# A change to a kernel

A Trainium2 kernel in Tile. Each change is traced through the code before it is run; then its result is given, and at the end why.

## The inputs

From the reference program:

~~~python
D_MODEL = 1024
BATCH = 1
SEQ = 2048
DEPTH = 1
HG_HEADS = 4
HG_KDIM = 128
HG_VDIM = 128
HG_WIDTH = HG_HEADS * HG_KDIM
CHUNK = 32
LRU_WIDTH = 512
LRU_BLOCKS = 8
LRU_BLOCK_DIM = LRU_WIDTH // LRU_BLOCKS
CONV_WIDTH = 4
LRU_C = 8.0
D_MIX = HG_WIDTH + LRU_WIDTH
D_IN = 4 * HG_WIDTH + 2 * LRU_WIDTH
D_FF = -(-8 * D_MODEL // (3 * 256)) * 256
EPS = 1e-6
kernel_name = 'hybrid_hgrn2_rglru_parallel_heads'
_drawn_inputs = setup_inputs
def setup_inputs(seed: int = 0) -> dict:
    key = jax.random.key(seed)
    ks = jax.random.split(key, 20)
    f32 = jnp.float32
    nrm = lambda k, shape, scale: (jax.random.normal(k, shape, f32) * scale)
    s_lru = jax.random.uniform(ks[12], (DEPTH, LRU_WIDTH), f32, 0.9, 0.999) ** (1.0 / LRU_C)
    return {
        'x': nrm(ks[0], (BATCH, SEQ, D_MODEL), 1.0),
        'mix_norm_w': 1.0 + nrm(ks[1], (DEPTH, D_MODEL), 0.02),
        'w_in': nrm(ks[2], (DEPTH, D_MODEL, D_IN), D_MODEL ** -0.5),
        'hg_lb': nrm(ks[3], (DEPTH + 1, HG_WIDTH), 0.5),
        'hg_norm_w': 1.0 + nrm(ks[4], (DEPTH, HG_VDIM), 0.02),
        'conv_w': nrm(ks[5], (DEPTH, CONV_WIDTH, LRU_WIDTH), CONV_WIDTH ** -0.5),
        'conv_b': nrm(ks[6], (DEPTH, LRU_WIDTH), 0.02),
        'lru_wa': nrm(ks[7], (DEPTH, LRU_BLOCKS, LRU_BLOCK_DIM, LRU_BLOCK_DIM), LRU_BLOCK_DIM ** -0.5),
        'lru_ba': nrm(ks[8], (DEPTH, LRU_WIDTH), 0.02),
        'lru_wx': nrm(ks[9], (DEPTH, LRU_BLOCKS, LRU_BLOCK_DIM, LRU_BLOCK_DIM), LRU_BLOCK_DIM ** -0.5),
        'lru_bx': nrm(ks[10], (DEPTH, LRU_WIDTH), 0.02),
        'lru_a': jnp.log(s_lru) - jnp.log1p(-s_lru),
        'w_out': nrm(ks[11], (DEPTH, D_MIX, D_MODEL), D_MIX ** -0.5),
        'ffn_norm_w': 1.0 + nrm(ks[13], (DEPTH, D_MODEL), 0.02),
        'w_gate_up': nrm(ks[14], (DEPTH, D_MODEL, 2 * D_FF), D_MODEL ** -0.5),
        'w_down': nrm(ks[15], (DEPTH, D_FF, D_MODEL), D_FF ** -0.5),
        'final_norm_w': 1.0 + nrm(ks[16], (D_MODEL,), 0.02),
    }
def setup_inputs(seed=0):
    import zlib
    import numpy as np
    out = dict(_drawn_inputs(seed))
    spreads = {}
    factors = {'mix_norm_w': 3.557,
     'hg_norm_w': 6.789,
     'lru_ba': 29.469,
     'lru_bx': 26.912,
     'ffn_norm_w': 11.897,
     'final_norm_w': 8.159,
     'conv_b': 3.298}
    for name, (base, spread) in spreads.items():
        noise = np.random.default_rng([zlib.crc32(name.encode()), seed]).standard_normal(out[name].shape)
        drawn = base * np.exp(spread * noise) if base else spread * noise
        out[name] = __import__('jax').numpy.asarray(drawn.astype(out[name].dtype))
    for name, factor in factors.items():
        out[name] = (out[name] * factor).astype(out[name].dtype)
    return out
~~~

## The kernel

This version passes the check below. Parts that the changes do not touch are left out, as marked.

~~~python
from contextlib import ExitStack
import concourse.bass as bass
import concourse.tile as tile
from concourse import mybir
from concourse._compat import with_exitstack
from concourse.masks import make_identity
F32 = mybir.dt.float32
F32R = mybir.dt.float32r
AF = mybir.ActivationFunctionType
ALU = mybir.AluOpType
P = 128
SEQ = 2048
D = 1024
KT = D // P
HEADS = 4
NU = 4
DFF = 2816
NF = DFF // P
EPS = 1e-6
T = 1024
CW = 512
NC = T // CW
TPC = CW // P
NTT = T // P
SUB = 32
NPAIR = NF // 2
C_LB0, C_LB1, C_CONVW, C_CONVB, C_BA, C_BX, C_A, C_NW, C_HN = 0, 4, 8, 24, 28, 32, 36, 40, 48
N_COLS = 49
@with_exitstack
def hybrid_layer(ctx: ExitStack, tc: tile.TileContext, x, x_t, norm_w, cols, w_in, gate_w, w_out, w_gu, w_down, out):
    nc = tc.nc
    const = ctx.enter_context(tc.tile_pool(name="const", bufs=1))
    sb = ctx.enter_context(tc.tile_pool(name="sb", bufs=1))
    small = ctx.enter_context(tc.tile_pool(name="small", bufs=2))
    psp = ctx.enter_context(tc.tile_pool(name="ps", bufs=4, space=bass.MemoryType.PSUM))
    dram = ctx.enter_context(tc.tile_pool(name="dram", bufs=1, space=bass.MemoryType.DRAM))
    def f(t):
        return t.bitcast(F32)
    def page(nm, dt=F32):
        return sb.tile([P, CW], dt, tag="pg", name=nm, bufs=16)
    def xin(nm):
        return sb.tile([P, CW], F32, tag="xin", name=nm, bufs=4)
    def block(nm, dt=F32R):
        return sb.tile([P, 4, CW], dt, tag="bt", name=nm, bufs=14)
    def wslot(nm, shape=(P, D)):
        return sb.tile(list(shape), F32R, tag="w", name=nm, bufs=9)
    def rawt(nm, shape=(P, D)):
        return sb.tile(list(shape), F32, tag="raw", name=nm, bufs=3)
    def late(nm):
        return sb.tile([P, CW], F32, tag="late", name=nm, bufs=5)
    def bank(nm):
        return psp.tile([P, CW], F32, tag="mm", name=nm)
    def aux(nm):
        return psp.tile([P, CW], F32, tag="aux", name=nm)
    ident = const.tile([P, P], F32, name="ident")
    make_identity(nc, ident)
    mask = const.tile([P, CW], mybir.dt.bfloat16, name="mask")
# ... lines 58 to 60 left out
    for i in range(2):
        s = const.tile([P, TPC, P], F32, name=f"sct{i}")
        nc.gpsimd.memset(s, 0.0)
        sc_t.append(s)
    carry = const.tile([P, 2, HEADS, P], F32, name="carry")
    nc.gpsimd.memset(carry[:, 0], 0.0)
    hist = const.tile([P, NU, 3], F32, name="hist")
    nc.gpsimd.memset(hist, 0.0)
    hst = const.tile([P, NU], F32, name="hst")
    nc.gpsimd.memset(hst, 0.0)
    v = nc.vector
    ones = const.tile([P, 1], F32, name="ones")
    nc.gpsimd.memset(ones, 1.0)
    tinies = const.tile([P, 17, 4], F32, name="tinies")
    n4 = [0]
    def tiny():
        n4[0] += 1
        return tinies[:, n4[0] - 1, :]
    mhalf = tiny()
    nc.gpsimd.memset(mhalf, -0.5)
    par = const.tile([P, N_COLS], F32, name="par")
# ... lines 82 to 87 left out
        nc.scalar.copy(out=gwh, in_=graw)
# ... lines 89 to 119 left out
    class Stream:
        def __init__(self, specs):
            self.specs, self.made, self.next = specs, {}, 0
        def emit(self, i):
            src, nm = self.specs[i]
            raw = rawt("raw_" + nm)
            nc.sync.dma_start(out=raw, in_=src)
            hi, lo = wslot("whi_" + nm), wslot("wlo_" + nm)
            nc.scalar.copy(out=hi, in_=raw)
            v.tensor_tensor(out=lo, in0=raw, in1=f(hi), op=ALU.subtract)
            self.made[i] = (hi, lo)
        def take(self, n=1):
            res = []
            for i in range(self.next, self.next + n):
                if i not in self.made:
                    self.emit(i)
                res.append(self.made.pop(i))
            self.next += n
            return res
        def ahead(self, n):
            for i in range(self.next, min(self.next + n, len(self.specs))):
                if i not in self.made:
                    self.emit(i)
    specs = []
    for half in range(2):
# ... lines 145 to 149 left out
    ws = Stream(specs)
    def wvec(i, nm):
        t = rawt(nm)
        nc.sync.dma_start(out=t, in_=norm_w[i].partition_broadcast(P))
        return t
    def rstd_of(parts, nm):
        ss = small.tile([P, 4], F32, tag="ss", name="ss_" + nm, bufs=6)
        for i, p in enumerate(parts):
            junk = late("jk_%s_%d" % (nm, i))
            nc.scalar.activation(out=junk, in_=p, func=AF.Square, scale=1.0 / 32.0, accum_out=ss[:, i : i + 1])
        rs = ss[:, 2:3]
        v.scalar_tensor_tensor(out=rs, in0=ss[:, 0:1], scalar=EPS, in1=ss[:, 1:2], op0=ALU.add, op1=ALU.add)
        nc.gpsimd.tensor_tensor(out=rs, in0=rs, in1=mhalf[:, 0:1], op=ALU.pow)
        return rs
    def split(dst, src, scale=None):
        if scale is None:
            nc.scalar.copy(out=dst[0], in_=src)
            v.tensor_tensor(out=dst[1], in0=src, in1=f(dst[0]), op=ALU.subtract)
        else:
            nc.scalar.activation(out=dst[0], in_=src, func=AF.Copy, scale=scale)
            v.scalar_tensor_tensor(out=dst[1], in0=src, scalar=scale, in1=f(dst[0]), op0=ALU.mult, op1=ALU.subtract)
    def act_tile(nm):
        return [[block(f"{nm}_{s}{n}") for n in range(2)] for s in range(2)]
    def part(xt, s, k, ts=slice(0, CW)):
        return xt[s][k // 4][:, k % 4, ts]
    def transposed(tt, n, src, nm):
        ps = aux("tp_%s_%d" % (nm, n))
        for j in range(4):
            nc.tensor.transpose(out=ps[:, j * P : (j + 1) * P], in_=src[:, j * P : (j + 1) * P], identity=ident)
        return ps.rearrange("p (k t) -> p k t", t=P)
    def transpose_in(dst, tt, n, src, nm, scale=None):
        split([dst[s][n][:, :, tt * P : (tt + 1) * P] for s in range(2)], transposed(tt, n, src, nm), scale)
    def feat_mm(w, xt, nm):
        ps = bank(nm)
        whi, wlo = w
        for k in range(KT):
            hi, lo = part(xt, 0, k), part(xt, 1, k)
            ks = slice(k * P, (k + 1) * P)
            nc.tensor.matmul(ps, lhsT=whi[:, ks], rhs=hi, start=(k == 0), stop=False)
            nc.tensor.matmul(ps, lhsT=wlo[:, ks], rhs=hi, start=False, stop=False)
            nc.tensor.matmul(ps, lhsT=whi[:, ks], rhs=lo, start=False, stop=(k == KT - 1))
        return ps
    def tok_mm(w4, xt, tt, nm):
        ps = bank(nm)
        tsl = slice(tt * P, (tt + 1) * P)
        for k in range(KT):
            whi, wlo = w4[k // 2]
            ks = slice((k % 2) * CW, (k % 2 + 1) * CW)
            hi, lo = part(xt, 0, k, tsl), part(xt, 1, k, tsl)
            nc.tensor.matmul(ps, lhsT=hi, rhs=whi[:, ks], start=(k == 0), stop=False)
            nc.tensor.matmul(ps, lhsT=hi, rhs=wlo[:, ks], start=False, stop=False)
            nc.tensor.matmul(ps, lhsT=lo, rhs=whi[:, ks], start=False, stop=(k == KT - 1))
        return ps
    def hg_pre(h, psq, psf, nm):
# ... lines 204 to 219 left out
        def q5(t):
            return t.rearrange("p (n c h s) -> p n c h s", c=2, h=2, s=SUB)
        def ha(t):
            return t.rearrange("p (m h s) -> p m h s", h=2, s=SUB)
# ... lines 224 to 226 left out
        eB = small.tile([P, TPC, 4], F32, tag="eB", name="eB" + nm)
        v.tensor_copy(out=eB, in_=eb.rearrange("p (n j s) -> p n j s", j=4, s=SUB)[:, :, :, SUB - 1])
        G = small.tile([P, TPC, 4], F32, tag="G", name="G" + nm)
# ... lines 230 to 234 left out
        def bc(t, j, w):
            return t[:, :, j : j + 1].broadcast_to([P, TPC, w])
        QI, W = page("QI" + nm), page("W" + nm)
        qv, ev, nv, iv, wv = q5(sq), q5(eb), q5(nx), q5(QI), q5(W)
        X, Y, A, B = 0, 1, 0, 1
# ... lines 240 to 259 left out
    def hg_mid(h, c, st, vt, nm):
        hs = slice(h * P, (h + 1) * P)
# ... lines 262 to 291 left out
        S = late("S" + nm)
# ... lines 293 to 298 left out
    def hg_post(h, st, vt, nm):
        hs = slice(h * P, (h + 1) * P)
# ... lines 301 to 306 left out
        ss = small.tile([P, TPC], F32, tag="oss", name="oss" + nm)
# ... lines 308 to 316 left out
    def lru_pre(u, psx, psg, nm):
        xp = sb.tile([P, CW + 4], F32, tag="pg", name="xp" + nm, bufs=16)
        v.tensor_copy(out=xp[:, 0:3], in_=hist[:, u, :])
        nc.scalar.copy(out=xp[:, 3 : 3 + CW], in_=psx)
# ... lines 321 to 324 left out
        def cw(k):
            return par[:, C_CONVW + k * 4 + u : C_CONVW + k * 4 + u + 1]
# ... lines 327 to 334 left out
    def lru_post(u, gl, xc, xh, xl, y, nm):
        pr, pi = aux("pr" + nm), aux("pi" + nm)
        for m, pg in enumerate((pr, pi)):
# ... lines 338 to 346 left out
        nc.scalar.activation(out=r, in_=r, func=AF.Exp, scale=nmsp[:, us])
        nc.gpsimd.tensor_tensor(out=ig, in0=ig, in1=xc, op=ALU.mult)
        v.tensor_tensor(out=xc, in0=r, in1=r, op=ALU.mult)
        v.scalar_tensor_tensor(out=t, in0=xc, scalar=1.0, in1=t, op0=ALU.add, op1=ALU.mult)
        nc.scalar.activation(out=t, in_=t, func=AF.Sqrt)
        v.tensor_tensor(out=ig, in0=ig, in1=t, op=ALU.mult)
        v.tensor_tensor_scan(out=t, data0=r, data1=ig, initial=hst[:, us], op0=ALU.mult, op1=ALU.add)
        nc.gpsimd.tensor_copy(out=hst[:, us], in_=t[:, CW - 1 : CW])
        v.tensor_tensor(out=y[:, u, :], in0=t, in1=gl, op=ALU.mult)
    def norm_first():
        xn = act_tile("xn0_0")
        for tt in range(TPC):
            nm = f"x0_0_{tt}"
            xs = load_x(0, 0, tt, nm)
            if tt == 0:
                wmix = wvec(0, "wmix")
                ws.ahead(2)
            rs = rstd_of(xs, nm)
            for n in range(2):
                v.scalar_tensor_tensor(
                    out=xs[n], in0=xs[n], scalar=rs, in1=wmix[:, n * CW : (n + 1) * CW], op0=ALU.mult, op1=ALU.mult
                )
                transpose_in(xn, tt, n, xs[n], nm)
        return xn
    def load_x(half, c, tt, nm):
        r0 = half * T + c * CW + tt * P
        xs = []
        for n in range(2):
            p = xin(f"{nm}_{n}") if half == 0 and c == 0 else page(f"{nm}_{n}")
            nc.sync.dma_start(out=p, in_=x[r0 : r0 + P, n * CW : (n + 1) * CW])
            xs.append(p)
        return xs
    def norm_steps(half, c):
        o = half * T + c * CW
        box = {}
        def stat(tt):
            nm = f"x{half}_{c}_{tt}"
            if tt == 0:
                box["dg"], box["pbc"] = late(f"dg{half}_{c}"), aux(f"tpb{half}_{c}")
            dg, pbc = box["dg"], box["pbc"]
            rs = rstd_of(load_x(half, c, tt, nm), nm)
            ts = slice(tt * P, (tt + 1) * P)
            nc.gpsimd.tensor_scalar(out=dg[:, ts], in0=ident, scalar1=rs, scalar2=None, op0=ALU.mult)
            nc.tensor.matmul(pbc[:, ts], lhsT=ones.broadcast_to([P, P]), rhs=dg[:, ts], start=True, stop=True)
        def apply(k):
            if k == 0:
                box["xn"] = act_tile(f"xn{half}_{c}")
            p = xin(f"xk{half}_{c}_{k}")
            nc.sync.dma_start(out=p, in_=x_t[k * P : (k + 1) * P, o : o + CW])
            v.scalar_tensor_tensor(
                out=p, in0=p, scalar=par[:, C_NW + k : C_NW + k + 1], in1=box["pbc"], op0=ALU.mult, op1=ALU.mult
            )
            split([part(box["xn"], s, k) for s in range(2)], p)
        return box, [lambda tt=tt: stat(tt) for tt in range(TPC)], [lambda k=k: apply(k) for k in range(KT)]
    def tt_(out, a, b, op, e=None):
        (e or v).tensor_tensor(out=out, in0=a, in1=b, op=op)
    LET = dict(p1="a", p2="b", p3="c", p4="d", p5="e", p6="f", p7="g")
    ADD, SUB_, MUL = ALU.add, ALU.subtract, ALU.mult
    def acts(src, nm):
        ops = {}
        held = []
        def put(name, k, p):
            split([ops[name][s][:, k, :] for s in range(2)], p)
        pages = {}
        def load(k):
            if k == 0:
                for name in ("p1", "p5", "p6", "p7", "p2"):
                    ops[name] = [block(f"act_{LET[name]}{s}_{nm}") for s in range(2)]
            b11, b12 = (xin(f"{t}{k}_{nm}") for t in ("b11_", "b12_"))
            b21, b22 = (page(f"{t}{k}_{nm}") for t in ("b21_", "b22_"))
            for p, n, c in ((b11, 0, 0), (b12, 0, 1), (b22, 1, 1), (b21, 1, 0)):
                nc.sync.dma_start(out=p, in_=src[n][k, :, c * CW : (c + 1) * CW])
            pages[k] = b11, b12, b21, b22
        def one(k):
            b11, b12, b21, b22 = pages[k]
            put("p1", k, b11)
            tt_(b11, b12, b11, SUB_)
            put("p5", k, b11)
        def two(k):
            b11, b12, b21, b22 = pages[k]
            tt_(b11, b22, b11, SUB_)
            tt_(b12, b22, b12, SUB_, nc.gpsimd)
            put("p2", k, b21)
            put("p6", k, b11)
            tt_(b21, b21, b11, SUB_)
            put("p7", k, b12)
            held.append((b22, b21))
        def rest(i):
            name = ("p3", "p4")[i]
            ops[name] = [block(f"act_{LET[name]}{s}_{nm}") for s in range(2)]
            for k in range(4):
                put(name, k, held[k][i])
        steps = [lambda: load(0)]
        for k in range(4):
            steps.append(lambda k=k: (one(k), load(k + 1) if k < 3 else None))
            steps.append(lambda k=k: two(k))
        return ops, steps, [lambda: rest(0), lambda: rest(1)]
    ORDER = ("p1", "p5", "p6", "p7", "p2", "p3", "p4")
    class Sums:
        def __init__(self, src, nm):
            self.src, self.nm, self.op, self.raw, self.done = src, nm, {}, [None, None], set()
        def load(self, i):
            r = rawt(f"raw{i}_{self.nm}", (P, 2, CW))
            nc.sync.dma_start(out=r, in_=self.src[:, :, i * CW : (i + 1) * CW].rearrange("u p k -> p u k"))
            self.raw[i] = r
        def make(self, i):
            (a11, a21), (a12, a22) = ([r[:, u, :] for u in range(2)] if r is not None else (None, None) for r in self.raw)
            nm, name = self.nm, ORDER[i]
            if name == "p1":
                x = a11
            elif name == "p5":
                self.s1 = x = late("s1" + nm)
                tt_(x, a21, a22, ADD)
            elif name == "p6":
                self.s2 = x = late("s2" + nm)
                tt_(x, self.s1, a11, SUB_)
            elif name == "p7":
                x = late("s3" + nm)
                tt_(x, a11, a21, SUB_)
            elif name == "p2":
                x = a12
            elif name == "p3":
                x = late("s4" + nm)
                tt_(x, a12, self.s2, SUB_)
            else:
                x = a22
            w = wslot(f"wgu_{LET[name]}_{nm}", (P, 2, CW))
            split([w[:, s, :] for s in range(2)], x)
            self.op[name] = w
    def product(ps, w, b, first):
        for k in range(4):
            ks = slice(k * P, (k + 1) * P)
            hi, lo = b[0][:, k, :], b[1][:, k, :]
            for n, (s, x) in enumerate(((0, hi), (1, hi), (0, lo))):
                nc.tensor.matmul(
                    ps, lhsT=w[:, s, ks], rhs=x, start=first and k + n == 0, stop=k == 3 and n == 2, skip_group_check=not first
                )
    quads = [(half, j, m) for half in range(2) for j in range(NPAIR) for m in range(2)]
    made = {}
    def sums(q):
        if q < len(quads) and q not in made:
            half, j, m = quads[q]
            f0 = m * NF + 2 * j
            made[q] = Sums(w_gu[f0 : f0 + 2], f"{half}_{j}_{m}")
        return made.get(q)
    def sums_start(q):
        s = sums(q)
        s.load(0)
        s.load(1)
    def ffn_up(half, bops, between=()):
        between = list(between)
        q0 = half * 2 * NPAIR
        for q in range(q0, q0 + 2 * NPAIR):
            _, j, m = quads[q]
            nm = f"{half}_{j}_{m}"
            s, nxt, nn = sums(q), sums(q + 1), sums(q + 2)
            mk = bank if m == 0 else aux
            b1, b3, b2, b4 = (mk(f"quad_{i}_{nm}") for i in "aefg")
            dst = dict(p1=b1, p5=b3, p6=b2, p7=b4, p2=b1, p3=b3, p4=b4)
            end = q == q0 + 2 * NPAIR - 1 and half == 0
            for i, name in enumerate(ORDER):
                if q == q0 and i not in s.done:
                    s.make(i)
                product(dst[name], s.op.pop(name), bops[name], i < 4)
                if name == "p1":
                    e1 = page("e1" + nm)
                    nc.scalar.copy(out=e1, in_=b1)
                elif name == "p5":
                    e5 = page("e5" + nm)
                    nc.scalar.copy(out=e5, in_=b3)
                elif name == "p6":
                    u2 = page("u2" + nm)
                    tt_(u2, e1, b2, ADD)
                elif name == "p7":
                    u3 = page("u3" + nm)
                    tt_(u3, u2, b4, ADD)
                    tt_(e5, u3, e5, ADD, nc.gpsimd)
                    if m == 0:
                        nc.scalar.activation(out=e5, in_=e5, func=AF.Silu)
                        sg22 = e5
                    else:
                        tt_(e5, e5, sg22, MUL, nc.gpsimd)
                        store(half, j, 1, 1, e5)
                elif name == "p2":
                    if m == 0:
                        sg11 = page("sg11" + nm)
                        nc.scalar.activation(out=sg11, in_=b1, func=AF.Silu)
                    else:
                        tt_(sg11, sg11, b1, MUL)
                        store(half, j, 0, 0, sg11)
                elif name == "p3":
                    tt_(e1, u2, b3, ADD)
                    if m == 0:
                        nc.scalar.activation(out=e1, in_=e1, func=AF.Silu)
                        sg12 = e1
                    else:
                        tt_(e1, e1, sg12, MUL)
                        store(half, j, 0, 1, e1)
                else:
                    tt_(u2, u2, b4, ADD)
                    if m == 0:
                        nc.scalar.activation(out=u2, in_=u2, func=AF.Silu)
                        sg21 = u2
                    else:
                        tt_(u2, u2, sg21, MUL)
                        store(half, j, 1, 0, u2)
                if nxt is not None and not end:
                    nxt.make(i)
                    nxt.done.add(i)
                if between:
                    between.pop(0)()
                if nn is not None and i in (0, 4) and quads[q + 2][0] == half:
                    nn.load(i // 4)
            made.pop(q)
    def store(half, j, u, c, p):
        nc.sync.dma_start(out=a_d[half][2 * j + u][c], in_=p)
    def ffn_down(half, c, extra=()):
        extra = list(extra)
        banks = [[(bank if n == 0 else aux)(f"pd{half}_{c}_{tt}_{n}") for n in range(2)] for tt in range(TPC)]
        ops = {}
        def ready(f):
            if f >= NF or f in ops:
                return
            nm = f"d{half}_{c}_{f}"
            p = xin("a" + nm)
            nc.sync.dma_start(out=p, in_=a_d[half][f][c])
            a = wslot("a" + nm, (P, 2, CW))
            split([a[:, s, :] for s in range(2)], p)
            raw = rawt("raw_" + nm)
            nc.sync.dma_start(out=raw, in_=w_down[f])
            hi, lo = wslot("whi_" + nm), wslot("wlo_" + nm)
            split((hi, lo), raw)
            ops[f] = (a, hi, lo)
        ready(0)
        for f in range(NF):
            ready(f + 1)
            ready(f + 2)
            a, whi, wlo = ops.pop(f)
            for tt in range(TPC):
                tsl = slice(tt * P, (tt + 1) * P)
                for n in range(2):
                    ps, nsl = banks[tt][n], slice(n * CW, (n + 1) * CW)
                    nc.tensor.matmul(ps, lhsT=a[:, 0, tsl], rhs=whi[:, nsl], start=(f == 0), stop=False)
                    nc.tensor.matmul(ps, lhsT=a[:, 0, tsl], rhs=wlo[:, nsl], start=False, stop=False)
                    nc.tensor.matmul(ps, lhsT=a[:, 1, tsl], rhs=whi[:, nsl], start=False, stop=(f == NF - 1))
            if f >= 6 and extra:
                extra.pop(0)()
        for e in extra:
            e()
        wfin = wvec(2, f"wfin{half}_{c}")
        for tt in range(TPC):
            g = c * TPC + tt
            r0 = half * T + g * P
            hp = []
            for n in range(2):
                p = page(f"hd{half}_{g}_{n}")
                nc.sync.dma_start(out=p, in_=h_d[half][g][n])
                tt_(p, p, banks[tt][n], ADD)
                hp.append(p)
            rs = rstd_of(hp, f"f{half}_{g}")
            for n in range(2):
                nsl = slice(n * CW, (n + 1) * CW)
                v.scalar_tensor_tensor(out=hp[n], in0=hp[n], scalar=rs, in1=wfin[:, nsl], op0=MUL, op1=MUL)
                nc.sync.dma_start(out=out[r0 : r0 + P, nsl], in_=hp[n])
    h_d = [[[dram.tile([P, CW], F32, name=f"h{i}_{g}_{n}") for n in range(2)] for g in range(NTT)] for i in range(2)]
    hn_d = [[dram.tile([4, P, T], F32, name=f"hn{i}_{n}") for n in range(2)] for i in range(2)]
    a_d = [[[dram.tile([P, CW], F32, name=f"a{i}_{k}_{c}") for c in range(2)] for k in range(NF)] for i in range(2)]
    bops = {}
    for half in range(2):
        t0 = half * T
        if half == 0:
            xt = [norm_first()]
            ws.ahead(4)
            nb, stats, applies = norm_steps(0, 1)
            for f_ in stats:
                f_()
            later = []
            lb, omlb, nomlb, msp, nmsp, gwh, gwl = parameters()
        for c in range(NC):
            if c == 1 and half == 0:
                for f_ in applies:
                    f_()
                xt.append(nb["xn"])
            xn = xt[c]
            if c == 0:
                wv = ws.take(4)
                vts = []
            vt = block(f"v{half}_{c}", F32)
            vts.append(vt)
            for tt in range(TPC):
                ps = tok_mm(wv, xn, tt, f"pv{half}_{c}_{tt}")
                nc.scalar.copy(out=vt[:, tt, :], in_=ps)
                if later:
                    later.pop(0)()
        ys = [block(f"y{half}_{c}", F32) for c in range(NC)]
        pend = []
        def run_pending():
            for p in pend:
                p.pop(0)()
            pend[:] = [p for p in pend if p]
        for s in range(8):
# ... lines 648 to 650 left out
            ws.ahead(2)
            for c in range(NC):
                nm = f"{half}_{s}_{c}"
                pa = feat_mm(wa, xt[c], "pa" + nm)
                run_pending()
                pb = feat_mm(wb, xt[c], "pb" + nm)
                if s % 2 == 0:
                    st = hg_pre(i, pa, pb, nm)
                    nxt = [
                        lambda i=i, st=st, c=c, nm=nm: hg_mid(i, c, st, vts[c], nm),
                        lambda i=i, st=st, c=c, nm=nm: hg_post(i, st, vts[c], nm),
                    ]
                else:
                    r = lru_pre(i, pa, pb, nm)
                    nxt = [lambda i=i, r=r, c=c, nm=nm: lru_post(i, *r, ys[c], nm)]
                pend.append(nxt)
        wg = ws.take(4)
        mixes = []
        for c in range(NC):
            for tt in range(TPC):
                ps = tok_mm(wg, xt[c], tt, f"pg{half}_{c}_{tt}")
                run_pending()
                sg = page(f"sg{half}_{c}_{tt}")
                nc.scalar.activation(out=sg, in_=ps, func=AF.Silu)
                v.tensor_tensor(out=vts[c][:, tt, :], in0=vts[c][:, tt, :], in1=sg, op=ALU.mult)
            mx = act_tile(f"mx{half}_{c}")
            for tt in range(TPC):
                transpose_in(mx, tt, 0, vts[c][:, tt, :], f"o{half}_{c}_{tt}", par[:, C_HN : C_HN + 1])
            for u in range(NU):
                split([part(mx, s, 4 + u) for s in range(2)], ys[c][:, u, :])
            mixes.append(mx)
        wffn = wvec(1, f"wffn{half}")
        if half == 0:
            boxes, steps = [], [[], []]
            for c in range(NC):
                nb, stats, applies = norm_steps(1, c)
                boxes.append(nb)
                steps[c] = stats + applies
        else:
            bops[0], st, last = acts(hn_d[0], "0")
            steps = [[], st]
        hp = {}
        def norm_h(half, g, wffn, hp):
            nm = f"hs{half}_{g}"
            rs = rstd_of(hp[g], nm)
            for n in range(2):
                p = hp[g][n]
                v.scalar_tensor_tensor(out=p, in0=p, scalar=rs, in1=wffn[:, n * CW : (n + 1) * CW], op0=MUL, op1=MUL)
                pt = transposed(g, n, p, nm)
                q = late(f"ht{nm}_{n}")
                nc.scalar.copy(out=q.rearrange("p (k t) -> p k t", t=P), in_=pt)
                nc.sync.dma_start(
                    out=hn_d[half][n][:, :, g * P : (g + 1) * P].rearrange("k p t -> p k t"), in_=q.rearrange("p (k t) -> p k t", t=P)
                )
        later = []
        for c in range(NC):
            todo = len(steps[c])
            for n in range(2):
                wo = ws.take(4)
                for tt in range(TPC):
                    g = c * TPC + tt
                    nm = f"h{half}_{g}_{n}"
                    xr = xin("xr" + nm)
                    nc.sync.dma_start(out=xr, in_=x[t0 + g * P : t0 + (g + 1) * P, n * CW : (n + 1) * CW])
                    ps = tok_mm(wo, mixes[c], tt, "po" + nm)
                    hp.setdefault(g, [None, None])[n] = page(nm)
                    v.tensor_tensor(out=hp[g][n], in0=xr, in1=ps, op=ALU.add)
                    nc.sync.dma_start(out=h_d[half][g][n], in_=hp[g][n])
                    if n == 1:
                        later.append(lambda half=half, g=g, wffn=wffn, hp=hp: norm_h(half, g, wffn, hp))
                    while len(later) > 1 and (n, c) != (1, 1):
                        later.pop(0)()
                    i = n * TPC + tt + 1
                    while steps[c] and todo - len(steps[c]) < -(-todo * i // 8):
                        steps[c].pop(0)()
                    if half == 1 and c == 1 and n == 1 and tt == 0:
                        sums_start(0)
                        sums(0).make(0)
                        sums(0).done.add(0)
        if half == 0:
            xt = [b["xn"] for b in boxes]
        else:
            first = sums(0)
            for i in range(1, 7):
                if i in (3, 5):
                    last.pop(0)()
                first.make(i)
                first.done.add(i)
            sums(1).load(0)
            sums(1).load(1)
    for half in range(2):
        ffn_up(half, bops[half], later if half == 0 else ())
        for c in range(NC):
            extra = ()
            if half == 0 and c == 1:
                bops[1], steps, last = acts(hn_d[1], "1")
                extra = steps + last
            ffn_down(half, c, extra)
        if half == 0:
            q = 2 * NPAIR
            sums_start(q)
            for i in range(7):
                sums(q).make(i)
                sums(q).done.add(i)
            sums(q + 1).load(0)
            sums(q + 1).load(1)
_INS = ["x", "x_t", "norm_w", "cols", "w_in", "gate_w", "w_out", "w_gu", "w_down"]
def _layout(i):
    import numpy as np
    a = {k: np.asarray(t) for k, t in i.items()}
    W = 512
    def by_rows(w):
        n = w.shape[1] // W
        w = w.reshape(4, 2, P, n, W).transpose(3, 0, 2, 1, 4)
        return w.reshape(n * 4, P, D)
    def by_cols(w):
        n = w.shape[1] // P
        return w.reshape(KT, P, n, P).transpose(2, 1, 0, 3).reshape(n, P, D)
    w = a["w_in"][0]
    q, f_, v_, g_, lx, lg = (w[:, j * W : (j + 1) * W] for j in range(6))
    units = [by_rows(v_)]
    for j in range(4):
        s = slice(j * P, (j + 1) * P)
        units += [by_cols(t[:, s]) for t in (q, f_, lx, lg)]
    units.append(by_rows(g_))
    def col(t):
        return t.reshape(-1, 4, P).transpose(2, 0, 1).reshape(P, -1)
    cols = [col(t) for t in (a["hg_lb"], a["conv_w"][0], a["conv_b"], a["lru_ba"], a["lru_bx"], a["lru_a"])]
    cols = np.concatenate(cols + [a["mix_norm_w"][0].reshape(KT, P).T, a["hg_norm_w"][0][:, None]], axis=1)
    gate_w = np.zeros((P, 2, NU, P), np.float32)
    for m, t in enumerate((a["lru_wa"][0], a["lru_wx"][0])):
        for b in range(8):
            o = (b % 2) * 64
            gate_w[o : o + 64, m, b // 2, o : o + 64] = t[b]
    return {
        "x": a["x"][0],
        "x_t": a["x"][0].T,
        "norm_w": np.stack([a["mix_norm_w"][0], a["ffn_norm_w"][0], a["final_norm_w"]]),
        "cols": cols,
        "w_in": np.concatenate(units, axis=0),
        "gate_w": gate_w.reshape(P, D),
        "w_out": by_rows(a["w_out"][0]),
        "w_gu": by_cols(a["w_gate_up"][0]),
        "w_down": a["w_down"][0].reshape(NF, P, D),
    }
def kernel(**inputs):
    import numpy as np
    import concourse.bacc as bacc
    from concourse.bass_utils import run_bass_kernel_spmd
    laid = _layout(inputs)
    nc = bacc.Bacc("TRN2", target_bir_lowering=False, num_devices=1, dynamic_dma_scratch_size=1024)
    arrays, args = {}, []
    for name in _INS:
        t = np.ascontiguousarray(laid[name])
        arrays["in_" + name] = t
        args.append(nc.dram_tensor("in_" + name, t.shape, mybir.dt.from_np(t.dtype), kind="ExternalInput").ap())
    o = nc.dram_tensor("out_h", (SEQ, D), mybir.dt.float32, kind="ExternalOutput").ap()
    with tile.TileContext(nc, schedule_with_timeline_sim=True) as tc:
        hybrid_layer(tc, *args, o)
    r = run_bass_kernel_spmd(nc, [arrays], core_ids=[0])
    return r.results[0]["out_h"].reshape(1, SEQ, D)
~~~

## The check

Each version is built for the chip and then run in the instruction-level simulator with its race detector on. The run must end, and the outputs must be finite and agree with the reference within bounds. A version can fail by a data race, a semaphore race, a deadlock, NaN or inf, wrong values, a read of memory that it has not written, or a refusal by the build. The simulator fills memory that was never written with NaN and refuses most reads of bytes that still belong to an earlier tile. Tile gives a tile its slot at its first write; tiles of one tag take their slots in the order in which the code first writes them, while other ready work may be reordered; a deadlock over slots is found when the kernel is built.

## Change 1, to the kernel above

~~~diff
--- before.py
+++ after.py
@@ -526,14 +526,14 @@
                         sg22 = e5
                     else:
                         tt_(e5, e5, sg22, MUL, nc.gpsimd)
-                        store(half, j, 1, 1, e5)
+                        a22 = e5
                 elif name == "p2":
                     if m == 0:
                         sg11 = page("sg11" + nm)
                         nc.scalar.activation(out=sg11, in_=b1, func=AF.Silu)
                     else:
                         tt_(sg11, sg11, b1, MUL)
-                        store(half, j, 0, 0, sg11)
+                        a11 = sg11
                 elif name == "p3":
                     tt_(e1, u2, b3, ADD)
                     if m == 0:
@@ -541,7 +541,7 @@
                         sg12 = e1
                     else:
                         tt_(e1, e1, sg12, MUL)
-                        store(half, j, 0, 1, e1)
+                        a21 = e1
                 else:
                     tt_(u2, u2, b4, ADD)
                     if m == 0:
@@ -549,7 +549,7 @@
                         sg21 = u2
                     else:
                         tt_(u2, u2, sg21, MUL)
-                        store(half, j, 1, 0, u2)
+                        store(half, j, a11, u2, a21, a22)
                 if nxt is not None and not end:
                     nxt.make(i)
                     nxt.done.add(i)
@@ -558,15 +558,32 @@
                 if nn is not None and i in (0, 4) and quads[q + 2][0] == half:
                     nn.load(i // 4)
             made.pop(q)
-    def store(half, j, u, c, p):
-        nc.sync.dma_start(out=a_d[half][2 * j + u][c], in_=p)
-    def ffn_down(half, c, extra=()):
-        extra = list(extra)
+    def store(half, j, a11, a12, a21, a22):
+        if (half, j) in PLAIN:
+            for u, c, p in ((0, 0, a11), (1, 0, a12), (0, 1, a21), (1, 1, a22)):
+                nc.sync.dma_start(out=a_d[half][2 * j + u][c], in_=p)
+            return
+        s1, s2, s3, s4 = (xin(f"as{i}_{half}_{j}") for i in range(4))
+        g = nc.gpsimd
+        tt_(s1, a21, a22, ADD, g)
+        tt_(s2, s1, a11, SUB_, g)
+        tt_(s3, a11, a21, SUB_, g)
+        tt_(s4, a12, s2, SUB_, g)
+        for name, p in (("p1", a11), ("p2", a12), ("p4", a22), ("p5", s1), ("p6", s2), ("p7", s3), ("p3", s4)):
+            nc.sync.dma_start(out=ao_d[half][name][j], in_=p)
+    def residual(half):
+        hp = [[page(f"hd{half}_{g}_{n}") for n in range(2)] for g in range(NTT)]
+        for g in range(NTT):
+            for n in range(2):
+                nc.sync.dma_start(out=hp[g][n], in_=h_d[half][g][n])
+        return hp
+    def down_plain(half, c, fs, hp, extra):
         banks = [[(bank if n == 0 else aux)(f"pd{half}_{c}_{tt}_{n}") for n in range(2)] for tt in range(TPC)]
         ops = {}
-        def ready(f):
-            if f >= NF or f in ops:
+        def ready(i):
+            if i >= len(fs) or i in ops:
                 return
+            f = fs[i]
             nm = f"d{half}_{c}_{f}"
             p = xin("a" + nm)
             nc.sync.dma_start(out=p, in_=a_d[half][f][c])
@@ -576,41 +593,154 @@
             nc.sync.dma_start(out=raw, in_=w_down[f])
             hi, lo = wslot("whi_" + nm), wslot("wlo_" + nm)
             split((hi, lo), raw)
-            ops[f] = (a, hi, lo)
+            ops[i] = (a, hi, lo)
         ready(0)
-        for f in range(NF):
-            ready(f + 1)
-            ready(f + 2)
-            a, whi, wlo = ops.pop(f)
+        for i in range(len(fs)):
+            ready(i + 1)
+            ready(i + 2)
+            a, whi, wlo = ops.pop(i)
             for tt in range(TPC):
                 tsl = slice(tt * P, (tt + 1) * P)
                 for n in range(2):
                     ps, nsl = banks[tt][n], slice(n * CW, (n + 1) * CW)
-                    nc.tensor.matmul(ps, lhsT=a[:, 0, tsl], rhs=whi[:, nsl], start=(f == 0), stop=False)
+                    nc.tensor.matmul(ps, lhsT=a[:, 0, tsl], rhs=whi[:, nsl], start=(i == 0), stop=False)
                     nc.tensor.matmul(ps, lhsT=a[:, 0, tsl], rhs=wlo[:, nsl], start=False, stop=False)
-                    nc.tensor.matmul(ps, lhsT=a[:, 1, tsl], rhs=whi[:, nsl], start=False, stop=(f == NF - 1))
-            if f >= 6 and extra:
+                    nc.tensor.matmul(ps, lhsT=a[:, 1, tsl], rhs=whi[:, nsl], start=False, stop=(i == len(fs) - 1))
+            if extra:
                 extra.pop(0)()
-        for e in extra:
-            e()
-        wfin = wvec(2, f"wfin{half}_{c}")
         for tt in range(TPC):
             g = c * TPC + tt
-            r0 = half * T + g * P
-            hp = []
             for n in range(2):
-                p = page(f"hd{half}_{g}_{n}")
-                nc.sync.dma_start(out=p, in_=h_d[half][g][n])
-                tt_(p, p, banks[tt][n], ADD)
-                hp.append(p)
-            rs = rstd_of(hp, f"f{half}_{g}")
-            for n in range(2):
-                nsl = slice(n * CW, (n + 1) * CW)
-                v.scalar_tensor_tensor(out=hp[n], in0=hp[n], scalar=rs, in1=wfin[:, nsl], op0=MUL, op1=MUL)
-                nc.sync.dma_start(out=out[r0 : r0 + P, nsl], in_=hp[n])
+                tt_(hp[g][n], hp[g][n], banks[tt][n], ADD)
+            finish(half, g, hp[g])
+    def finish(half, g, hp):
+        if g not in fin:
+            fin[g] = wvec(2, f"wfin{half}_{g}") if g % TPC == 0 else fin[g - 1]
+        r0 = half * T + g * P
+        rs = rstd_of(hp, f"f{half}_{g}")
+        for n in range(2):
+            nsl = slice(n * CW, (n + 1) * CW)
+            v.scalar_tensor_tensor(out=hp[n], in0=hp[n], scalar=rs, in1=fin[g][:, nsl], op0=MUL, op1=MUL)
+            nc.sync.dma_start(out=out[r0 : r0 + P, nsl], in_=hp[n])
+    fin = {}
+    DORDER = ("p1", "p2", "p6", "p5", "p3", "p7", "p4")
+    class Group:
+        def __init__(self, half, j0, n):
+            self.half, self.j0, self.n, self.nm = half, j0, n, f"{half}_{j0}"
+            self.a, self.w, self.b, self.raws = {}, {}, None, {}
+        def load(self):
+            wv = w_down[2 * self.j0 : 2 * (self.j0 + self.n)].rearrange("(g u) p (n w) -> u n p g w", u=2, n=2)
+            self.b = {}
+            for u, n in ((0, 0), (1, 0), (0, 1), (1, 1)):
+                t = block(f"wd{'ab'[u]}{'xy'[n]}_{self.nm}", F32)
+                nc.sync.dma_start(out=t[:, 0 : self.n, :], in_=wv[u, n])
+                self.b[u, n] = t
+        def fetch(self, i):
+            name = DORDER[i]
+            rs = []
+            for k in range(0, self.n, 2):
+                m = min(2, self.n - k)
+                r = rawt(f"ra_{LET[name]}{k}_{self.nm}", (P, 2, CW))
+                j = self.j0 + k
+                nc.sync.dma_start(out=r[:, 0:m, :], in_=ao_d[self.half][name][j : j + m].rearrange("g p t -> p g t"))
+                rs.append(r)
+            self.raws[i] = rs
+        def make(self, i, q):
+            name = DORDER[i]
+            if q >= self.n:
+                return
+            if q == 0:
+                self.w[name] = [block(f"wd_{LET[name]}{s}_{self.nm}") for s in range(2)]
+                self.a[name] = []
+            if q % 2 == 0:
+                self.a[name].append([wslot(f"aop_{LET[name]}{s}{q}_{self.nm}", (P, 2, CW)) for s in range(2)])
+            b = {k: t[:, q, :] for k, t in self.b.items()}
+            if name == "p6":
+                if q == 0:
+                    self.t2 = block(f"wdt_{self.nm}", F32)
+                tt_(self.t2[:, q, :], b[1, 1], b[0, 0], SUB_)
+            x = {"p1": b[0, 0], "p2": b[1, 0], "p5": b[0, 0], "p3": b[1, 1], "p7": b[0, 1], "p4": b[1, 0]}.get(name)
+            if name == "p6":
+                x = self.t2[:, q, :]
+            split([self.w[name][s][:, q, :] for s in range(2)], x)
+            split([self.a[name][q // 2][s][:, q % 2, :] for s in range(2)], self.raws[i][q // 2][:, q % 2, :])
+            if name == "p1":
+                tt_(b[0, 0], b[0, 1], b[0, 0], SUB_, nc.gpsimd)
+            elif name == "p6":
+                tt_(b[1, 0], b[1, 0], self.t2[:, q, :], SUB_, nc.gpsimd)
+                tt_(b[0, 1], b[1, 1], b[0, 1], SUB_, nc.gpsimd)
+    def down_quads(half, groups, hp, last):
+        groups = [Group(half, j0, n) for j0, n in groups]
+        seq = [(g, i) for g in groups for i in range(7)]
+        def fetch(s):
+            if s < len(seq):
+                seq[s][0].fetch(seq[s][1])
+        def make(s, q):
+            if s < len(seq):
+                seq[s][0].make(seq[s][1], q)
+        groups[0].load()
+        fetch(0)
+        for q in range(4):
+            make(0, q)
+        fetch(1)
+        for s, (gr, i) in enumerate(seq):
+            name, nm = DORDER[i], gr.nm
+            end = gr is groups[-1]
+            if name == "p1":
+                e1, e5 = {}, {}
+            if name in ("p1", "p5"):
+                ma = [bank(f"pda{name[1]}_{tt}_{nm}") for tt in range(TPC)]
+            elif name in ("p6", "p7"):
+                mb = [aux(f"pdb{name[1]}_{tt}_{nm}") for tt in range(TPC)]
+            ps_ = mb if name in ("p6", "p7", "p4") else ma
+            a, w = gr.a.pop(name), gr.w.pop(name)
+            first = name in ("p1", "p6", "p5", "p7")
+            for tt in range(TPC):
+                tsl = slice(tt * P, (tt + 1) * P)
+                ps = ps_[tt]
+                for q in range(gr.n):
+                    ahi, alo = (a[q // 2][z][:, q % 2, tsl] for z in range(2))
+                    whi, wlo = (w[z][:, q, :] for z in range(2))
+                    for n, (x, y) in enumerate(((ahi, whi), (ahi, wlo), (alo, whi))):
+                        nc.tensor.matmul(
+                            ps, lhsT=x, rhs=y, start=first and q + n == 0, stop=q == gr.n - 1 and n == 2, skip_group_check=not first
+                        )
+                h00, h01 = hp[tt]
+                h10, h11 = hp[TPC + tt]
+                if name == "p1":
+                    e1[tt] = late(f"e1_{tt}_{nm}")
+                    nc.scalar.copy(out=e1[tt], in_=ps)
+                elif name == "p2":
+                    tt_(h00, h00, ps, ADD)
+                elif name == "p6":
+                    tt_(e1[tt], e1[tt], ps, ADD)
+                    tt_(h01, h01, e1[tt], ADD, nc.gpsimd)
+                elif name == "p5":
+                    e5[tt] = xin(f"e5_{tt}_{nm}")
+                    nc.scalar.copy(out=e5[tt], in_=ps)
+                    tt_(h10, h10, e1[tt], ADD, nc.gpsimd)
+                elif name == "p3":
+                    tt_(h01, h01, ps, ADD)
+                    tt_(h11, h11, e1[tt], ADD, nc.gpsimd)
+                    if end and last:
+                        finish(half, tt, hp[tt])
+                elif name == "p7":
+                    tt_(e5[tt], e5[tt], ps, ADD)
+                    tt_(h11, h11, e5[tt], ADD, nc.gpsimd)
+                else:
+                    tt_(h10, h10, ps, ADD)
+                    if end and last:
+                        finish(half, TPC + tt, hp[TPC + tt])
+                make(s + 1, tt)
+                if tt == 1:
+                    fetch(s + 2)
+            if name == "p5" and not end:
+                groups[groups.index(gr) + 1].load()
     h_d = [[[dram.tile([P, CW], F32, name=f"h{i}_{g}_{n}") for n in range(2)] for g in range(NTT)] for i in range(2)]
     hn_d = [[dram.tile([4, P, T], F32, name=f"hn{i}_{n}") for n in range(2)] for i in range(2)]
-    a_d = [[[dram.tile([P, CW], F32, name=f"a{i}_{k}_{c}") for c in range(2)] for k in range(NF)] for i in range(2)]
+    PLAIN = [(0, j) for j in range(8, NPAIR)]
+    a_d = {0: {2 * j + u: [dram.tile([P, CW], F32, name=f"a{2 * j + u}_{c}") for c in range(2)] for _, j in PLAIN for u in range(2)}}
+    ao_d = [{name: dram.tile([NPAIR, P, CW], F32, name=f"ao{i}_{name}") for name in ORDER} for i in range(2)]
     bops = {}
     for half in range(2):
         t0 = half * T
@@ -690,19 +820,21 @@
             bops[0], st, last = acts(hn_d[0], "0")
             steps = [[], st]
         hp = {}
-        def norm_h(half, g, wffn, hp):
-            nm = f"hs{half}_{g}"
-            rs = rstd_of(hp[g], nm)
+        def scale_h(half, g, wffn, hp):
+            rs = rstd_of(hp[g], f"hs{half}_{g}")
             for n in range(2):
                 p = hp[g][n]
                 v.scalar_tensor_tensor(out=p, in0=p, scalar=rs, in1=wffn[:, n * CW : (n + 1) * CW], op0=MUL, op1=MUL)
-                pt = transposed(g, n, p, nm)
+        def turn_h(half, g, hp):
+            nm = f"hs{half}_{g}"
+            for n in range(2):
+                pt = transposed(g, n, hp[g][n], nm)
                 q = late(f"ht{nm}_{n}")
                 nc.scalar.copy(out=q.rearrange("p (k t) -> p k t", t=P), in_=pt)
                 nc.sync.dma_start(
                     out=hn_d[half][n][:, :, g * P : (g + 1) * P].rearrange("k p t -> p k t"), in_=q.rearrange("p (k t) -> p k t", t=P)
                 )
-        later = []
+        later, turns = [], []
         for c in range(NC):
             todo = len(steps[c])
             for n in range(2):
@@ -717,9 +849,13 @@
                     v.tensor_tensor(out=hp[g][n], in0=xr, in1=ps, op=ALU.add)
                     nc.sync.dma_start(out=h_d[half][g][n], in_=hp[g][n])
                     if n == 1:
-                        later.append(lambda half=half, g=g, wffn=wffn, hp=hp: norm_h(half, g, wffn, hp))
-                    while len(later) > 1 and (n, c) != (1, 1):
-                        later.pop(0)()
+                        later.append(lambda half=half, g=g, wffn=wffn, hp=hp: scale_h(half, g, wffn, hp))
+                        turns.append(lambda half=half, g=g, hp=hp: turn_h(half, g, hp))
+                    if (n, c) != (1, 1):
+                        if len(turns) > 2 or (n == 0 and turns):
+                            turns.pop(0)()
+                        if later:
+                            later.pop(0)()
                     i = n * TPC + tt + 1
                     while steps[c] and todo - len(steps[c]) < -(-todo * i // 8):
                         steps[c].pop(0)()
@@ -727,6 +863,7 @@
                         sums_start(0)
                         sums(0).make(0)
                         sums(0).done.add(0)
+        later = [lambda a=later, b=turns, i=i: ([a.pop(0)()] if a else 0, b.pop(0)() if i > 1 and b else 0) for i in range(7)]
         if half == 0:
             xt = [b["xn"] for b in boxes]
         else:
@@ -740,13 +877,14 @@
             sums(1).load(1)
     for half in range(2):
         ffn_up(half, bops[half], later if half == 0 else ())
-        for c in range(NC):
-            extra = ()
-            if half == 0 and c == 1:
-                bops[1], steps, last = acts(hn_d[1], "1")
-                extra = steps + last
-            ffn_down(half, c, extra)
+        hp = residual(half)
         if half == 0:
+            down_quads(0, ((0, 4), (4, 4)), hp, False)
+            bops[1], steps, last = acts(hn_d[1], "1")
+            extra = steps + last
+            for c in range(NC):
+                down_plain(0, c, range(16, NF), hp, extra)
+            fin.clear()
             q = 2 * NPAIR
             sums_start(q)
             for i in range(7):
@@ -754,6 +892,8 @@
                 sums(q).done.add(i)
             sums(q + 1).load(0)
             sums(q + 1).load(1)
+        else:
+            down_quads(1, ((0, 4), (4, 4), (8, 3)), hp, True)
 _INS = ["x", "x_t", "norm_w", "cols", "w_in", "gate_w", "w_out", "w_gu", "w_down"]
 def _layout(i):
     import numpy as np
~~~

### Trace

1. Hunks in the diff's order.
 - `ffn_up`: three of the four stores become names `a22`, `a11`, `a21` (pages, tag `pg`), and one `store(half, j, a11, u2, a21, a22)` follows `p4`.
 - `store`: writes `a_d` for pairs in `PLAIN`; otherwise builds four `xin` tiles on GpSimd and writes seven operands to `ao_d`.
 - `residual`: 16 `pg` tiles, loaded from `h_d`.
 - `down_plain`: the old `ffn_down` over a list `fs`, popping `extra` on every trip and adding into `hp`.
 - `finish`, `fin`: final norm; `wfin` in tag `raw`.
 - `Group`, `down_quads`: seven-product scheme for the down projection; tags `bt`, `raw`, `w`, `late`, `xin`, PSUM `mm` and `aux`.
 - DRAM: `a_d` shrinks to pairs 8 to 10 of half 0; `ao_d` is new.
 - `norm_h` splits into `scale_h` and `turn_h`, with `turns` and a rewrapped `later`.
 - Final loop: `residual`, `down_quads`, `acts`, `down_plain`.

2. `store` names. Old calls put `e5` at u=1,c=1, `sg11` at 0,0, `e1` at 0,1 and `u2` at 1,0. The new plain tuple `(0, 0, a11), (1, 0, a12), (0, 1, a21), (1, 1, a22)` matches. u is the feature block and c the token block, so as token-by-feature blocks a21 is tokens 1, features 0. All seven names of `ORDER` are written for each non-plain j before any fetch. Half 0 reads j 0..7 from `ao_d` and features 16..21 from `a_d`; half 1 has no plain pair and reads j 0..10. No DRAM byte is read without a writer.

3. Algebra of `down_quads`. After `p1`, `b[0,0]` becomes b12-b11 = t1. At `p6`, t2 = b22-t1, then `b[1,0]` = b21-t2 = -t4 and `b[0,1]` = b22-b12 = t3. Operands: p5 uses t1, p3 uses b22, p7 uses t3, p4 uses -t4.
 h00 gets p1+p2 from one bank group. h01 gets (p1+p6) and then (p5+p3). h10 gets (p1+p6) and (p7-a22·t4). h11 gets (p1+p6) and (p5+p7). These are the four output blocks, so the values agree.

4. PSUM there: `ma` takes four `mm` banks at p1 and again at p5; `mb` takes four `aux` banks at p6 and p7. p2, p3 and p4 start with `first` false onto the bank of p1, p5 and p7. Each group owns a whole bank, so the Trainium skill's rule in "PSUM — Partial Sum Buffer" that a starting matmul clears the written-bits of its whole bank does no harm here. `e1[tt]` and `e5[tt]` are copied before the adding product; that write waits on the read under Tile.

5. Could `raw` (3 slots) lock in the last group? At p3, `wfin` takes one slot while p7's two raws hold the others. At tt=1 the p4 fetch takes the first p7 raw's slot after `make(s+1, 1)`; its second tile waits for p7's second raw, freed by `make(s+1, 2)`. That make needs `w` tiles: 4 of p3 plus 4 of p7 is 8 of 9. It does not need the waiting DMA, so this moves on.
 `late`: four `e1` plus two junk tiles in `finish`; `e1[tt]` has its last read just before `finish`, leaving two of five. `xin`: exactly four `e5`. `bt`: about 12 of 14 at the overlap with the next group's load. Closed.

6. `later`/`turns`. At c=0,n=1 g0 and g1 turn, g2 and g3 turn at c=1,n=0, and four stay for the seven wrappers: scales at wrappers 0..3, turns at 2..5, each after its scale. Half 0's seven are consumed over the eight `tok_mm` trips of the next half. In half 1, pages peak at 8 of `hp` plus 8 of `held`, which is 16 of 16, and `rest` then frees the latter without needing a page. Closed.

7. Pages in the final loop. `residual(0)` makes `NTT` * 2 = 8 * 2 = 16 tiles of tag `pg`, `bufs=16`, all written by DMA at once. The last access to `hp[g]` is in `finish`; for half 0 `down_quads(..., False)` never calls it. So all 16 slots stay taken until `down_plain(0, 0, ...)` reaches `finish(half, g, hp[g])`, after its six trips.
 Meanwhile `extra = steps + last` is popped from trip 0, and `load` takes `b21, b22 = (page(...))`. Does anything that leads to `finish` wait for those pages?

8. Run of `down_plain` with c=0, `fs` = 16..21, tag `xin` with 4 slots, first-write order as in the code:
 - `ready(0)`: p0. Trip 0: p1, p2; `load(0)`: b11_0, b12_0 in `xin`; b22_0, b21_0 in `pg`, which has no slot.
 - Trip 1: `ready(3)`: p3; then `one(0)` and `load(1)`: b11_1, b12_1.
 - Trip 2: `ready(4)`: p4; then `two(0)`.
 p0 to p3 are freed by their `split`, so b11_0, b12_0, b11_1 and b12_1 occupy all four slots. p4 must wait for one of them.

9. What frees them? `one(0)` reads b11_0 and b12_0, but `two(0)` still does `tt_(b11, b22, b11, SUB_)` and `tt_(b12, b22, b12, SUB_, nc.gpsimd)`. Both read b22_0, whose first write has no page slot. Block 1's pair waits in `two(1)` on b22_1, also a page.
 A page comes free only from `finish(0, g, ...)`, after `tt_(hp[g][n], hp[g][n], banks[tt][n], ADD)`. Each bank's group ends with `stop=(i == len(fs) - 1)`, i = 5, and trip 4 needs the split of p4.
 The cycle: p4 waits for an `xin` slot, that slot for `two(0)`, `two(0)` for b22_0, b22_0 for a page, the page for `finish`, `finish` for trip 4, trip 4 for p4.

10. Could reordering escape it? p4's first write cannot go before b11_1 and b12_1, since one tag's first writes follow code order. They are free to take their slots, since their loads read only `hn_d[1]`, complete by then. Moving other ready work does not create a page: `residual` precedes `acts` in the code, so its 16 tiles come first in `pg`. The old `ffn_down` took its `hd` pages only after `extra` was drained, two at a time, so no page was held across these loads.

11. Remaining places: the GpSimd operations in `store` and `make` use SBUF only; `v` operations take one PSUM input each. `r[:, 0:m, :]` and `t[:, 0 : self.n, :]` leave the unused part unread when n is 3, since `make` returns when `q >= self.n`, and products run over `gr.n`. The left-out lines do not touch these slots at that point.

12. Forecast: the algebra, names and banks hold, and nothing earlier is refused by the printed lines. The slot cycle of steps 7 to 9 does not depend on the schedule: 16 pages held by `residual` against `load`'s pages, closed by four `xin` slots. The build's slot allocation is expected to find the deadlock.

Verdict before the run: it deadlocks (chance of passing: 4 in 100).

### Result

The version deadlocked.

~~~text
DeadlockException: Deadlock detected!
Tile b22_0_1_11818 (needed by I-11821, InstDMACopy from kernel.py::418) is waiting for a slot of tag 'pg' of pool 'sb' (bufs=16); all of that tag's slots are held by hd0_0_0_10486, hd0_0_1_10487, hd0_1_0_10488, hd0_1_1_10489, hd0_2_0_10490, hd0_2_1_10491, hd0_3_0_10492, hd0_3_1_10493, hd0_4_0_10494, hd0_4_1_10495, hd0_5_0_10496, hd0_5_1_10497, hd0_6_0_10498, hd0_6_1_10499, hd0_7_0_10500, hd0_7_1_10501.
Tile ad0_0_20_11871 (needed by I-11872, InstDMACopy from kernel.py::589) is waiting for a slot of tag 'xin' of pool 'sb' (bufs=4); all of that tag's slots are held by b11_0_1_11815, b11_1_1_11863, b12_0_1_11816, b12_1_1_11864.
Tile raw_d0_1_16_12100 (needed by I-12101, InstDMACopy from kernel.py::593) is waiting for a slot of tag 'raw' of pool 'sb' (bufs=3); all of that tag's slots are held by raw_d0_0_20_11876, raw_d0_0_21_11920, wfin0_0_12035.
If the tiles on a line above must be live at the same time, raise bufs= for their tag or give some of them another tag.
  line 948, in kernel: with tile.TileContext(nc, schedule_with_timeline_sim=True) as tc:
~~~

## Trying a fix

Steps 7 to 9 found it: `b22_0` waits for `pg`, all 16 held by `hd0_*`; `ad0_0_20` waits for `xin`, held by blocks 0 and 1. `load` must follow the c=0 `finish` calls, which free eight pages; leftover `extra` needs draining.

~~~diff
--- before.py
+++ after.py
@@ -609,4 +609,6 @@
             if extra:
                 extra.pop(0)()
+        while extra:
+            extra.pop(0)()
         for tt in range(TPC):
             g = c * TPC + tt
@@ -884,5 +886,5 @@
             extra = steps + last
             for c in range(NC):
-                down_plain(0, c, range(16, NF), hp, extra)
+                down_plain(0, c, range(16, NF), hp, extra if c == 1 else [])
             fin.clear()
             q = 2 * NPAIR
~~~

With c=0 no `acts` page is requested before `finish` frees eight, exactly what four `load` calls need. In c=1 `xin` can then fill with blocks 0 and 1, but `two(0)` runs and releases them. Six of eleven steps go with the trips and five are drained before the adds; `bt` reaches 14 of 14. The risk is a later fault in half 1's `down_quads`, or a value bound, which the deadlock hid. Chance of passing: 77 in 100.

The patched version passed the check.

The pass confirms that the slot cycle is gone; the patched version was not run on a chip. The patch cures the fault and keeps the change, but gives up the overlap of `acts` with the trips of c=0. No run tested the drain alone. "`load` must follow" says too much: pages from another tag with free slots would do too. "releases them" is false: `two(0)` ends only block 0's pair, `two(1)` block 1's.

## Why change 1 failed

The deciding rule comes from the message and the check's text: a tile waits for a slot of its tag, and first writes within a tag keep code order. At least some of the tiles that fill a tag must therefore be released by work that needs no further tile of it, directly or through another tag. The earlier kernel drained `extra` before taking its `hd` pages, so its loads met no such wait.

On a chip. The build stops while the instructions are being ordered, so no program exists and nothing reaches a chip.

The trace in hindsight. The forecast was right. Steps 7 to 9 decided it. The result bears out step 10: reordering found no escape. The failing version's build ended before step 5's count for the last group of `down_quads` could be tested as a program; the patched version, which keeps those lines, passed. Step 11 rested partly on left-out lines, and its "one PSUM input each" should be at most one: the subtraction into `self.t2` reads SBUF only. The third waiting tile, raw_d0_1_16 behind wfin0_0, was not forecast; it follows from the same circle.

To carry over. When a change loads long-lived tiles earlier, count how many slots of their tag they fill, and check whether any work that must finish before they are released first writes a tile of that tag with no slot left, or of another tag whose slots are held by work, such as an interleaved helper, that waits for one.
